# A change to a kernel

A Trainium2 kernel in Tile. Each change is traced through the code before it is run; then its result is given, and at the end why.

## The inputs

From the reference program:

~~~python
D_MODEL = 1024
BATCH = 1
SEQ = 512
DEPTH = 2
CHUNK = 64
Q_BLOCK = 128
MLA_HEADS = 8
Q_LORA = 384
KV_LORA = 256
QK_NOPE = 64
QK_ROPE = 32
V_HEAD = 64
ROPE_THETA = 10000.0
MLSTM_HEADS = 8
MLSTM_HEAD_DIM = 64
MLSTM_W = MLSTM_HEADS * MLSTM_HEAD_DIM
MLSTM_CONV = 4
D_FF = 2816
FFN_CONV = 3
MLA_W = MLA_HEADS * V_HEAD
IN_SIZES = (Q_LORA, KV_LORA, QK_ROPE,
            MLSTM_W, MLSTM_W, MLSTM_W, MLSTM_W,
            MLSTM_HEADS, MLSTM_HEADS,
            D_MODEL, D_MODEL)
IN_COLS = sum(IN_SIZES)
CTX_LEN = 256
GRID_W = 64
N_MIXERS = 2
N_HEADS = 16
N_KV_HEADS = 4
HEAD_DIM = D_MODEL // N_HEADS
KV_GROUP = N_HEADS // N_KV_HEADS
ROPE_PAIRS_PER_AXIS = HEAD_DIM // 4
CONV_WIDTH = 31
CONV_PAD = CONV_WIDTH // 2
D_FF_2 = (((8 * D_MODEL + 2) // 3 + 255) // 256) * 256
N_CONV_LAYERS = (DEPTH + N_MIXERS - 1) // N_MIXERS
N_ATTN_LAYERS = DEPTH // N_MIXERS
N_MOD = 6
EPS = 1e-6
_drawn_inputs = setup_inputs
def setup_inputs(seed=0):
    out = dict(first_inputs(seed))
    for name, value in second_inputs(seed + 1).items():
        if name != "x":
            out[name + "_2"] = value
    return out
def setup_inputs(seed=0):
    import zlib
    import numpy as np
    out = dict(_drawn_inputs(seed))
    spreads = {}
    factors = {'norm_mix_w': 8.0,
     'q_norm_w': 8.0,
     'kv_norm_w': 8.0,
     'mlstm_conv_b': 43.517,
     'mlstm_head_norm_w': 8.0,
     'norm_ffn_w': 5.924,
     'ffn_conv_b': 6.013,
     'final_norm_w': 2.758,
     'conv_b_pw1_2': 27.241,
     'conv_b_dw_2': 8.0,
     'conv_ln_g_2': 13.242,
     'conv_ln_b_2': 64.0,
     'conv_b_pw2_2': 54.486,
     'attn_q_g_2': 8.0,
     'attn_k_g_2': 8.0,
     'b_mod_2': 3.123}
    for name, (base, spread) in spreads.items():
        noise = np.random.default_rng([zlib.crc32(name.encode()), seed]).standard_normal(out[name].shape)
        drawn = base * np.exp(spread * noise) if base else spread * noise
        out[name] = __import__('jax').numpy.asarray(drawn.astype(out[name].dtype))
    for name, factor in factors.items():
        out[name] = (out[name] * factor).astype(out[name].dtype)
    return out
~~~

## The kernel

This version passes the check below. Parts that the changes do not touch are left out, as marked.

~~~python
from contextlib import ExitStack
import numpy as np
import concourse.bass as bass
import concourse.tile as tile
from concourse import mybir
F32 = mybir.dt.float32
F32R = mybir.dt.float32r
I32 = mybir.dt.int32
AF = mybir.ActivationFunctionType
ALU = mybir.AluOpType
AX = mybir.AxisListType
PSUM = bass.MemoryType.PSUM
DRAM = bass.MemoryType.DRAM
D = 1024
T = 512
TC = 256
KD = 8
FF = 2816
EPS = 1e-6
NEG = -1e30
_CONST = {}
def _constants():
    parts = []
    def put(name, a):
        a = np.asarray(a, np.float32)
        assert a.shape[0] == 128
        a = a.reshape(128, -1)
        o = sum(p.shape[1] for p in parts)
        _CONST[name] = (o, a.shape[1])
        parts.append(a)
# ... lines 31 to 46 left out
CONSTS = _constants()
class Stream:
    def __init__(self, n, c):
        self.n = n
        self.c = c
        self.x = None
        self.xd = None
        self.halves = [slice(i, i + 256) for i in range(0, n, 256)]
class Squares:
    def __init__(self, net, st, pe=False):
        self.net = net
        self.st = st
        self.pe = pe
        self.begun = set()
        self.count = {}
        self.psum = {}
        self.done = {}
        self.acc = None if pe else net.st(st, "acc", "acc")
    def ones(self, pt, src, n, first, last):
        g = n // 128
        m = 128 // g
        for i in range(g):
            self.net.nc.tensor.matmul(
                pt[m * i:m * i + m], lhsT=self.net.ones[:, :m], rhs=src[:, i * 128:(i + 1) * 128], start=first, stop=last,
            )
    def add(self, sl, src, square=True):
        nc = self.net.nc
        w = sl.stop - sl.start
        if self.pe:
            c = self.count.get(sl.start, 0)
            if c == 0:
                self.psum[sl.start] = self.net.ps(128, "nrm", "nm")
            sq = src
            if square:
# ... lines 81 to 93 left out
    def total(self, sl):
        if self.pe:
            return self.psum[sl.start]
        blocks = range(sl.start, sl.stop, 128)
        pt = self.net.ps(2 * len(blocks), "nrm", "nm")
        for i, b in enumerate(blocks):
            self.net.nc.tensor.matmul(
                pt[:, 2 * i:2 * i + 2], lhsT=self.acc[:, b:b + 128], rhs=self.net.ones[:, 0:2], start=True, stop=True,
            )
        return pt
class Net:
    HP = 300
    def __init__(self, tc, a, out, stop=None):
        self.tc = tc
        self.nc = tc.nc
        self.a = a
        self.out = out
        self.stop = stop
        self.fillers = []
        self.npsum = 0
        self.dual = False
    def pool(self, stack, name, reuse="tile", **kw):
        return stack.enter_context(self.tc.tile_pool(name=name, bufs=1, reuse_waits=reuse, **kw))
    def open_tags(self, pool, tags):
        self.tag_pool.update({t: (pool, b) for t, b in tags.items()})
    def t(self, tag, name, shape=(128, 512), dt=F32):
        pool, bufs = self.tag_pool[tag]
        return pool.tile(list(shape), dt, name=name, tag=tag, bufs=bufs)
    def st(self, st, tag, name, dt=F32):
        return self.t(tag + st.c, name, (128, st.n), dt)
    def psum(self, **tags):
        self.pstack.close()
        self.npsum += 1
        self.pbufs = tags
        self.pp = self.pool(self.pstack, f"ps{self.npsum}", space=PSUM)
    def ps(self, n=512, name="pt", tag="pt"):
        return self.pp.tile([128, n], F32, name=name, tag=tag, bufs=self.pbufs[tag])
    def tiny(self, shape, name, bufs=6, dt=F32):
        return self.tp.tile(list(shape), dt, name=name, tag=name, bufs=bufs)
    def split(self, src, hi, lo):
        nc = self.nc
        nc.scalar.copy(hi, src)
        nc.vector.tensor_tensor(lo, src, hi.bitcast(F32), ALU.subtract)
    def spill(self, t, name):
        d = self.dp.tile(list(t.shape), F32, name=name)
        self.nc.sync.dma_start(out=d, in_=t)
        return d
    def reload(self, d, t):
        self.nc.sync.dma_start(out=t, in_=d)
        return t
    def load_x(self, st, k, sl, tag):
        t = self.t(tag, "xr", (128, sl.stop - sl.start))
        self.nc.sync.dma_start(out=t, in_=st.xd[k][:, sl])
        return t
    def spill_x(self, st, name):
        st.xd = [self.spill(t, f"{name}_{k}") for k, t in enumerate(st.x)]
    def wraw(self, src, k0, nk, c0, n, hp=None):
        t = self.wp.tile([128, nk, n], F32, name="wraw", tag="raw", bufs=self.nraw)
        with self.tc.high_priority(offset=self.HP if hp is None else hp):
            self.nc.sync.dma_start(
                out=t, in_=src[k0 * 128:(k0 + nk) * 128, c0:c0 + n].rearrange("(k p) n -> p k n", p=128)
            )
        return t
    def wsplit(self, raw, nk, n):
        hi = self.wp.tile([128, nk, n], F32R, name="whi", tag="whi", bufs=self.nw)
        lo = self.wp.tile([128, nk, n], F32R, name="wlo", tag="wlo", bufs=self.nw)
        with self.tc.high_priority(offset=self.HP):
            self.split(raw, hi, lo)
        return hi, lo
    def mm3(self, out, quads, first=True, last=True):
        n = len(quads)
        for i, (sh, sl, mh, ml) in enumerate(quads):
            for j, (x, y) in enumerate(((sh, mh), (sh, ml), (sl, mh))):
                self.nc.tensor.matmul(
                    out, lhsT=x, rhs=y,
                    start=first and i == 0 and j == 0, stop=last and i == n - 1 and j == 2,
                )
    def cols(self, src, k0, nk, c0, ncols, key=lambda m: m, raws=()):
        units = []
        for i, c in enumerate(range(0, ncols, 256)):
            w = min(256, ncols - c)
            box = list(raws[i:i + 1])
            def raw(c=c, w=w, box=box):
                if not box:
                    box.append(self.wraw(src, k0, nk, c0 + c, w))
                return box[0]
            for j in range(0, w, 128):
                units.append((
                    key((c + j) // 128),
                    lambda raw=raw, j=j: self.wsplit(raw()[:, :, j:j + 128], nk, 128),
                ))
        return units
    def mm(self, unit, act, sl, out, m=128):
        hi, lo = unit
        self.mm3(out, [(hi[:, k, :m], lo[:, k, :m], h[:, sl], l[:, sl]) for k, (h, l) in enumerate(zip(*act))])
    def outs(self, count, acts):
        res = [[] for _ in range(count)]
        for t, act in enumerate(acts):
            n = act[0][0].shape[-1]
            for j in range(count):
                if t == 0:
                    res[j].append(self.ps(n))
                else:
                    if j % 2 == 0:
                        pair = self.ps(n * min(2, count - j), "pq", "pq")
                    res[j].append(pair[:, n * (j % 2):n * (j % 2) + n])
        return res
# ... lines 201 to 211 left out
                        pt = self.ps(sl.stop - sl.start, "pt")
# ... lines 213 to 230 left out
    def fill(self, n=1):
        while n and self.fillers:
            try:
                next(self.fillers[0])
                n -= 1
            except StopIteration:
                self.fillers.pop(0)
    def finish(self, gen):
        while any(g is gen for g in self.fillers):
            self.fill()
    def setup(self, stack):
        nc, a = self.nc, self.a
        self.kp = self.pool(stack, "const")
        self.tp = self.pool(stack, "tiny")
        self.wp = self.pool(stack, "w")
        self.dp = self.pool(stack, "dram", reuse="pool", space=DRAM)
        self.gstack = stack.enter_context(ExitStack())
        self.gpool = self.pool(self.gstack, "psg", space=PSUM)
        self.pstack = stack.enter_context(ExitStack())
        self.psum(pt=6, nm=1)
        self.tag_pool = {}
        self.nraw = 2
        self.nw = 4
        cst = self.kp.tile([128, CONSTS.shape[1]], F32, name="cst")
        nc.sync.dma_start(out=cst, in_=a["consts"])
        self.k = {n: cst[:, o:o + w] for n, (o, w) in _CONST.items()}
        self.ident = self.k["ident"]
        self.ones = self.kp.tile([128, 128], F32, name="ones")
        nc.vector.memset(self.ones, 1.0)
        self.eps = self.kp.tile([128, 1], F32, name="eps")
        nc.vector.memset(self.eps, EPS)
    def vectors(self):
        nc, a = self.nc, self.a
        rows = []
        v1 = lambda ap: ap.rearrange("(r p) -> r p", p=128)
        def add(name, ap, n):
            rows.append((name, ap, n))
        add("c", a["c"].rearrange("b (r p) -> (b r) p", p=128), 8)
        add("c2", a["c_2"].rearrange("b (r p) -> (b r) p", p=128), 8)
        add("cc2", v1(a["c_ctx_2"]), 8)
        for l in range(2):
            add(f"ada_b{l}", v1(a["ada_b"][l]), 48)
            add(f"nmix{l}", v1(a["norm_mix_w"][l]), 8)
            add(f"qn{l}", v1(a["q_norm_w"][l]), 3)
            add(f"kvn{l}", v1(a["kv_norm_w"][l]), 2)
            add(f"mcw{l}", a["mlstm_conv_w"][l].rearrange("j (r p) -> (j r) p", p=128), 32)
            add(f"mcb{l}", v1(a["mlstm_conv_b"][l]), 8)
            add(f"hn{l}", v1(a["mlstm_head_norm_w"][l]), 4)
            add(f"nffn{l}", v1(a["norm_ffn_w"][l]), 8)
            add(f"fcw{l}", a["ffn_conv_w"][l].rearrange("j (r p) -> (j r) p", p=128), 132)
            add(f"fcb{l}", v1(a["ffn_conv_b"][l]), 44)
        add("fin", v1(a["final_norm_w"]), 8)
        for l in range(2):
            add(f"b_mod{l}", v1(a["b_mod_2"][l]), 48)
            add(f"ng{l}", a["norm_g_2"][l].rearrange("j (r p) -> (j r) p", p=128), 32)
        add("bpw1", v1(a["conv_b_pw1_2"][0]), 16)
        add("bdw", v1(a["conv_b_dw_2"][0]), 8)
        add("dww", a["conv_w_dw_2"][0].rearrange("j (r p) -> (j r) p", p=128), 248)
        add("lng", v1(a["conv_ln_g_2"][0]), 8)
        add("lnb", v1(a["conv_ln_b_2"][0]), 8)
        add("bpw2", v1(a["conv_b_pw2_2"][0]), 8)
        total = sum(n for _, _, n in rows)
        ng = -(-total // 128)
        vec = self.kp.tile([128, ng * 128], F32, name="vec")
        self.v = {}
        o = 0
        pieces = [[] for _ in range(ng)]
        for name, ap, n in rows:
            self.v[name] = vec[:, o:o + n]
            done = 0
            while done < n:
                g, r = divmod(o + done, 128)
                step = min(n - done, 128 - r)
                pieces[g].append((r, step, ap[done:done + step]))
                done += step
            o += n
        def load(g, tag=None):
            if tag:
                stage = self.t(tag, "vstage", (128, 128))
            else:
                stage = self.tp.tile([128, 128], F32, name="vstage", tag="scr", bufs=2)
            used = 0
            for r, step, ap in pieces[g]:
                nc.scalar.dma_start(out=stage[r:r + step], in_=ap)
                used = r + step
            pt = self.ps(128, "vt", "nm")
            nc.tensor.transpose(pt[:, :used], stage[:used], self.ident[:used, :used])
            nc.vector.tensor_copy(vec[:, g * 128:g * 128 + used], pt[:, :used])
        def rest(tag):
            for g in range(1, ng):
                load(g, tag)
                yield
        load(0)
        return rest
    def load_tokens(self, src, st, tag, acc, stage=None):
        nc = self.nc
        st.x = [self.st(st, tag, f"x{k}") for k in range(KD)]
        for tb in range(st.n // 128):
            if stage:
                t = self.t(stage, "xin", (128, D))
            else:
                t = self.wp.tile([128, D], F32, name="xin", tag="raw", bufs=self.nraw)
            nc.sync.dma_start(out=t, in_=src[tb * 128:(tb + 1) * 128, :])
            for q in range(2):
                pt = self.ps(512, "xt")
                for j in range(4):
                    nc.tensor.transpose(pt[:, j * 128:(j + 1) * 128], t[:, (q * 4 + j) * 128:(q * 4 + j + 1) * 128], self.ident)
                for j in range(4):
                    dst = st.x[q * 4 + j][:, tb * 128:(tb + 1) * 128]
                    if j % 2:
                        nc.scalar.copy(dst, pt[:, j * 128:(j + 1) * 128])
                    else:
                        nc.vector.tensor_copy(dst, pt[:, j * 128:(j + 1) * 128])
            if tb % 2:
                sl = slice(tb * 128 - 128, tb * 128 + 128)
                for k in range(KD):
                    acc.add(sl, st.x[k][:, sl])
                acc.done[sl.start] = self.rstd(acc, sl, D)
    def silu_cols(self, names):
        nc = self.nc
        t = self.kp.tile([128, KD, 32], F32, name="cs")
        nc.vector.memset(t, 0.0)
        for i, n in enumerate(names):
            nc.scalar.activation(t[:, :, i], self.v[n], AF.Silu)
        return t
    def gemv(self, src, bias, outs, sections, tag="gv"):
        nc = self.nc
        for s in sections:
            pt = self.gpool.tile([128, 256], F32, name="gv", tag="gv", bufs=1)
            for k in range(KD):
                for i in range(2):
                    w = self.t(tag + "w", "gvw")
                    c = s * 1024 + i * 512
                    nc.sync.dma_start(out=w, in_=src[k * 128:(k + 1) * 128, c:c + 512])
                    for j in range(2):
                        b = 64 * i + 32 * j
                        nc.tensor.matmul(
                            pt[b:b + 32], lhsT=self.cs[:, k], rhs=w[:, j * 256:(j + 1) * 256], start=k == 0, stop=k == KD - 1,
                        )
                yield
            e = self.t("s", "gve", (128, 256))
            nc.scalar.copy(e, pt)
            tr = self.gpool.tile([128, 256], F32, name="gt", tag="gv", bufs=1)
            for c in range(2):
                nc.tensor.transpose(tr[:, c * 128:(c + 1) * 128], e[:, c * 128:(c + 1) * 128], self.ident)
            trv = tr.rearrange("p (c j r) -> p j c r", c=2, j=4)
            for i, o in outs.items():
                nc.vector.tensor_tensor(
                    o[s].rearrange("p (j c) -> p j c", j=4), trv[:, :, :, i],
                    bias[:, s * 8:(s + 1) * 8].rearrange("p (j c) -> p j c", j=4), ALU.add,
                )
    def gemv1(self, src, bias, out, sections, tag="gv", width=512):
        nc = self.nc
        g = width // 128
        for s in sections:
            for c0 in range(0, 1024, width):
                acc = self.t(tag + "a", "gva", (128, width))
                for k in range(KD):
                    w = self.t(tag + "w", "gvw", (128, width))
                    c = s * 1024 + c0
                    nc.sync.dma_start(out=w, in_=src[k * 128:(k + 1) * 128, c:c + width])
                    if k == 0:
                        nc.vector.tensor_scalar(acc, w, self.cs[:, 0, 0:1], None, ALU.mult)
                    else:
                        nc.vector.scalar_tensor_tensor(acc, w, self.cs[:, k, 0:1], acc, ALU.mult, ALU.add)
                    if k % 2 or width == 1024:
                        yield
                if width == 1024:
                    pt = self.ps(2 * g, "gv")
                else:
                    pt = self.gpool.tile([128, 2 * g], F32, name="gv", tag="gv", bufs=1)
                for j in range(g):
                    nc.tensor.matmul(
                        pt[:, 2 * j:2 * j + 2], lhsT=acc[:, j * 128:(j + 1) * 128], rhs=self.ones[:, 0:2], start=True, stop=True,
                    )
                m = slice(c0 // 128, c0 // 128 + g)
                nc.vector.tensor_tensor(
                    out[s][:, m], pt.rearrange("p (j t) -> p j t", t=2)[:, :, 0], bias[:, s * 8:(s + 1) * 8][:, m], ALU.add,
                )
    def mod_tiles(self, name):
        return [self.kp.tile([128, 8], F32, name=f"{name}{s}") for s in range(6)]
    def start_gemv(self, g):
        self.fillers.append(g)
        return g
    def scale_cols(self, sc, w, name):
        t = self.tiny([128, KD], name, bufs=2)
        self.nc.vector.scalar_tensor_tensor(t, sc, 1.0, w, ALU.add, ALU.mult)
        return t
    def rstd(self, acc, sl, width):
        nc = self.nc
        if sl.start in acc.done:
            return acc.done[sl.start]
        pt = acc.total(sl)
        w = pt.shape[-1]
        r = self.tiny([128, 128], "rsm", bufs=2)[:, :w]
        nc.scalar.activation(r, pt, AF.Sqrt, bias=self.eps, scale=1.0 / width)
        nc.vector.reciprocal(r, r)
        return self.spread(acc.st, r, slice(0, sl.stop - sl.start), sl.stop - sl.start)
    def spread(self, st, r, sl, total):
        n = sl.stop - sl.start
        pb = self.ps(n, "nrb", "nm")
        rows = r.shape[-1] == 128
        m = 128 * 128 // total
        for i in range(n // 128):
            b = i + sl.start // 128
            if rows:
                lhsT, rhs = self.ident[:, m * b:m * b + 1].to_broadcast([128, 128]), r
            else:
                lhsT, rhs = r[:, 2 * b:2 * b + 1].to_broadcast([128, 128]), self.ident
            self.nc.tensor.matmul(pb[:, i * 128:(i + 1) * 128], lhsT=lhsT, rhs=rhs, start=True, stop=True)
        rb = self.t("s" + st.c, "rb", (128, n))
        self.nc.scalar.copy(rb, pb)
        return rb
    def new_h(self, st, tag="h"):
        h = [self.st(st, tag, "h", F32R) for _ in range(2 * KD)]
        return h[0::2], h[1::2]
    def norm_part(self, st, h, acc, sl, a, b):
        nc = self.nc
        r = self.rstd(acc, sl, D)
        w = sl.stop - sl.start
        for k in range(KD):
            u = self.t("s" + st.c, "u", (128, w))
            hi, lo = h[0][k][:, sl], h[1][k][:, sl]
            nc.vector.scalar_tensor_tensor(u, st.x[k][:, sl], a[:, k:k + 1], r, ALU.mult, ALU.mult)
            nc.scalar.activation(hi, u, AF.Identity, bias=b[:, k:k + 1])
            nc.vector.scalar_tensor_tensor(lo, u, b[:, k:k + 1], hi.bitcast(F32), ALU.add, ALU.subtract)
    def norm(self, st, acc, a, b):
        h, step = self.normer(st, a, b)
        for sl in st.halves:
            step(sl, acc)
        return h
    def normer(self, st, a, b):
        h = []
        def step(sl, acc):
            if not h:
                h.extend(self.new_h(st))
            self.norm_part(st, h, acc, sl, a, b)
        return h, step
    def attn_out(self, yp, sums, tag="y"):
        nc = self.nc
        inv = self.tiny([128, 2, 4], "sinv", bufs=2)
        nc.vector.reciprocal(inv, sums)
        rb = self.ps(512, "rb", "b")
        for b in range(4):
            for e in range(2):
                nc.tensor.matmul(
                    rb[64 * e:64 * e + 64, b * 128:(b + 1) * 128], lhsT=inv[:, e, b:b + 1].to_broadcast([128, 64]),
                    rhs=self.ident, start=True, stop=True,
                )
        y = self.t("yt", "y")
        nc.scalar.copy(y, rb)
        nc.vector.tensor_tensor(y, yp, y, ALU.mult)
        hi = self.t(tag, "yh", dt=F32R)
        lo = self.t(tag, "yl", dt=F32R)
        self.split(y, hi, lo)
        return hi, lo
class First(Net):
    def run(self, st, late):
        nc, a = self.nc, self.a
        rstack, gstack, mstack = ExitStack(), ExitStack(), ExitStack()
        self.open_tags(self.pool(rstack, "xf", side="right"), dict(x=8, f=8))
        self.open_tags(self.pool(gstack, "gv", side="right"), dict(gva=1, gvw=3))
        sstack = ExitStack()
        self.open_tags(self.pool(sstack, "first", side="right"), dict(gsa=2, gsw=9))
        acc = Squares(self, st, pe=True)
        self.load_tokens(a["x"][0], st, "x", acc, "gsw")
        self.cs = self.silu_cols(["c", "c2", "cc2"])
        mods = [self.mod_tiles(f"mod{l}") for l in range(2)]
        ada = (lambda sec: self.gemv(a["ada_w"][0], self.v["ada_b0"], {0: mods[0]}, sec),
               lambda sec: self.gemv1(a["ada_w"][1], self.v["ada_b1"], mods[1], sec))
        raws = []
        for k, _ in enumerate(zip(
            self.gemv1(a["ada_w"][0], self.v["ada_b0"], mods[0], (1,), "gs", 1024),
            self.gemv(a["ada_w"][0], self.v["ada_b0"], {0: mods[0]}, (0,), "gs"),
            strict=True,
        )):
            if k in (4, 5):
                raws.append(self.wraw(a["w_in"][0], 0, KD, 256 * len(raws), 256, 0))
        sstack.close()
        self.fillers.append(late("p"))
        self.open_tags(self.pool(mstack, "mix", side="right"), dict(yt=1, g=2, qT=4, p=3, kv8=2, kT=4))
        self.pos_tables()
        gen = [self.start_gemv(ada[0]((2, 3, 4, 5))), self.start_gemv(ada[1](range(6)))]
        self.second_gemv()
        self.kT = [[self.t("kT", f"kT{i}{j}", (96, 512), F32R) for j in range(2)] for i in range(2)]
        mix = lambda l: (self.scale_cols(mods[l][1], self.v[f"nmix{l}"], "acol"), mods[l][0])
        ffn = lambda l: (self.scale_cols(mods[l][4], self.v[f"nffn{l}"], "acol"), mods[l][3])
        h = self.norm(st, acc, *mix(0))
        if self.stop == "norm":
            st.x = [t.bitcast(F32) for t in h[0]]
        for l in range(2):
            if self.stop != "norm":
                h = self.mixer(l, st, h, mods[l][2], gen[l], lambda: self.normer(st, *ffn(l)), () if l else raws)
            if self.stop in ("norm", f"mixer{l}"):
                mstack.close()
                gstack.close()
                return rstack
            if l:
                mstack.close()
            else:
                self.finish(gen[1])
            nxt, step = self.final_normer(st) if l else self.normer(st, *mix(1))
            self.ffn(l, st, h, mods[l][5], step, self.open_ctx if l else None)
            h = nxt
            if self.stop == f"ffn{l}":
                if l == 0:
                    mstack.close()
                gstack.close()
                return rstack
        gstack.close()
        self.spill_x(st, "x1")
        self.h0 = h
        return rstack
    def final_normer(self, st):
        nc = self.nc
        cols = self.mod_cols(0, 0, 0)
        sq = Squares(self, st, pe=True)
        h, step = self.normer(st, *cols)
        def final(sl, acc):
            r = self.rstd(acc, sl, D)
            for k in range(KD):
                x = st.x[k][:, sl]
                nc.vector.scalar_tensor_tensor(x, x, self.v["fin"][:, k:k + 1], r, ALU.mult, ALU.mult)
                sq.add(sl, x)
            step(sl, sq)
        return h, final
    def start2(self, st, late):
        rstack, gstack = ExitStack(), ExitStack()
        self.open_tags(self.pool(rstack, "xf", side="right"), dict(x=8, f=8))
        self.open_tags(self.pool(gstack, "gv", side="right"), dict(gvw=3))
        for _ in late("s"):
            pass
        self.cs = self.silu_cols(["c", "c2", "cc2"])
        self.second_gemv()
        acc = Squares(self, st)
        self.load_tokens(self.a["x"][0], st, "x", acc)
        self.wide_psum()
        self.open_ctx()
        gstack.close()
        self.h0 = self.norm(st, acc, *self.mod_cols(0, 0, 0))
        self.spill_x(st, "x1")
        return rstack
    def wide_psum(self):
        for g in self.gen2:
            self.finish(g)
        self.pstack.close()
        self.gstack.close()
        self.psum(pt=4, pq=2, nm=2)
    def second_gemv(self):
        a = self.a
        self.mods2 = [[self.mod_tiles(f"m2{l}x"), self.mod_tiles(f"m2{l}c")] for l in range(2)]
        self.gen2 = [self.start_gemv(self.gemv(a["w_mod_2"][l], self.v[f"b_mod{l}"], {1: self.mods2[l][0], 2: self.mods2[l][1]}, range(6)))
                     for l in range(2)]
    def mod_cols(self, l, j, t):
        m = self.mods2[l][t]
        i = 0 if j == 0 else 3
        return self.scale_cols(m[i + 1], self.norm_g(l, 2 * j), f"acol{t}"), m[i]
    def norm_g(self, l, j):
        return self.v[f"ng{l}"][:, 8 * j:8 * j + 8]
    def pos_tables(self):
        nc, a = self.nc, self.a
        pi = self.kp.tile([128, 4], I32, name="posi")
        nc.scalar.dma_start(out=pi, in_=a["positions"].rearrange("o (b p) -> p (o b)", p=128))
        pf = self.kp.tile([128, 4], F32, name="posf")
        nc.vector.tensor_copy(pf, pi)
        ang = self.kp.tile([128, 4, 16], F32, name="ang")
        n = self.kp.tile([128, 4, 16], F32, name="angn")
        for b in range(4):
            nc.vector.tensor_scalar(ang[:, b], self.k["inv"], pf[:, b:b + 1], None, ALU.mult)
        magic = float(1.5 * 2 ** 23)
        tp = 2 * np.pi
        c1 = 6.28125
        c2 = float(np.round((tp - c1) * 2 ** 20) / 2 ** 20)
        c3 = float(np.float32(tp - c1 - c2))
        nc.vector.tensor_scalar(n, ang, float(1 / tp), magic, ALU.mult, ALU.add)
        nc.vector.tensor_scalar(n, n, magic, None, ALU.subtract)
        for c in (c1, c2, c3):
            nc.vector.scalar_tensor_tensor(ang, n, -c, ang, ALU.mult, ALU.add)
        self.sin = self.kp.tile([128, 4, 16], F32, name="sin")
        self.cos = self.kp.tile([128, 4, 16], F32, name="cos")
        nc.scalar.activation(self.sin, ang, AF.Sin)
        nc.scalar.activation(self.cos, ang, AF.Sin, scale=0.5)
        nc.vector.tensor_tensor(self.cos, self.cos, self.cos, ALU.mult)
        nc.vector.tensor_scalar(self.cos, self.cos, -2.0, 1.0, ALU.mult, ALU.add)
    def rope(self, x, heads, tb=None):
        nc = self.nc
        bs = slice(0, 4) if tb is None else slice(tb, tb + 1)
        nb = bs.stop - bs.start
        x1, x2 = x[:, :, :, 0:16], x[:, :, :, 16:32]
        shp = [128, nb, heads, 16]
        cos = self.cos[:, bs, None, :].to_broadcast(shp)
        sin = self.sin[:, bs, None, :].to_broadcast(shp)
        t = self.tiny([128, 4] + shp[1:], "scr", bufs=2)
        nc.vector.tensor_tensor(t[:, 0], x1, cos, ALU.mult)
        nc.gpsimd.tensor_tensor(t[:, 1], x2, sin, ALU.mult)
        nc.vector.tensor_tensor(t[:, 2], x2, cos, ALU.mult)
        nc.gpsimd.tensor_tensor(t[:, 3], x1, sin, ALU.mult)
        nc.vector.tensor_tensor(x1, t[:, 0], t[:, 1], ALU.subtract)
        nc.vector.tensor_tensor(x2, t[:, 2], t[:, 3], ALU.add)
    def mixer(self, l, st, h, gate, gen, nxt, raws):
        nc, a = self.nc, self.a
        hh, hl = h
        w_in = a["w_in"][l]
        acts = [h]
        self.spill_x(st, f"xd{l}")
        parts = [(0, sl) for sl in st.halves]
        cq, ckv, acc = [], [], {}
        def ev_c(lst, nm, wname, tag):
            def f(m, t, sl, pt):
                sq = self.t("s", "sq")
                nc.scalar.activation(sq, pt, AF.Square)
                if m:
                    nc.vector.tensor_tensor(sq, sq, acc[nm], ALU.add)
                acc[nm] = sq
                w = self.v[f"{wname}{l}"][:, m:m + 1]
                hi = self.t(tag, nm + "h", dt=F32R)
                lo = self.t(tag, nm + "l", dt=F32R)
                nc.scalar.activation(hi, pt, AF.Copy, scale=w)
                nc.vector.scalar_tensor_tensor(lo, pt, w, hi.bitcast(F32), ALU.mult, ALU.subtract)
                lst.append((hi, lo))
            return f
        rst = {}
        def rms_tok(nm, width, scale):
            pt = self.ps(8, "st", "nm")
            for tb in range(4):
                nc.tensor.matmul(
                    pt[:, 2 * tb:2 * tb + 2], lhsT=acc[nm][:, tb * 128:(tb + 1) * 128], rhs=self.ones[:, 0:2],
                    start=True, stop=True,
                )
            r = self.tiny([128, 8], "r" + nm, bufs=2)
            nc.scalar.activation(r, pt, AF.Sqrt, bias=self.eps, scale=1.0 / width)
            nc.vector.reciprocal(r, r)
            if scale is not None:
                nc.vector.tensor_scalar(r, r, scale, None, ALU.mult)
            rst[nm] = r
        ev_q, ev_k = ev_c(cq, "cq", "qn", "f"), ev_c(ckv, "ck", "kvn", "y")
        self.gemm(
            self.cols(w_in, 0, KD, 0, 640, raws=raws), acts,
            lambda m, *r: ev_q(m, *r) if m < 3 else ev_k(m - 3, *r), parts, lead=4,
        )
        rms_tok("cq", 384, float(96 ** -0.5))
        rms_tok("ck", 256, None)
        raw = self.wp.tile([128, KD, 96], F32, name="wmisc", tag="raw", bufs=self.nraw)
        with self.tc.high_priority(offset=self.HP):
            for o, c0 in ((0, 640), (32, 2720), (64, 2728)):
                nc.sync.dma_start(out=raw[:, :, o:o + 32], in_=w_in[:, c0:c0 + 32].rearrange("(k p) n -> p k n", p=128))
        unit = self.wsplit(raw, KD, 96)
        misc = self.ps()
        self.mm(unit, h, slice(0, T), misc[:96], m=96)
        krt = self.t("p", "krt", (32, 512))
        nc.scalar.copy(krt, misc[0:32])
        gb = self.tiny([8, 2], "gateb", bufs=2)
        nc.scalar.dma_start(out=gb, in_=a["mlstm_gate_b"][l].rearrange("(g h) -> h g", g=2))
        gates = []
        for i in range(2):
            r = self.t("s", "grow", (8, 512))
            nc.scalar.activation(r, misc[32 + 32 * i:40 + 32 * i], AF.Identity, bias=gb[:, i:i + 1])
            gates.append(self.spill(r, f"grow{l}{i}"))
        pt = self.ps(128, "krp", "nm")
        for tb in range(4):
            nc.tensor.transpose(pt[:, tb * 32:(tb + 1) * 32], krt[:, tb * 128:(tb + 1) * 128], self.ident[:32, :32])
        krk = self.t("p", "krk", (128, 4, 1, 32))
        nc.scalar.copy(krk.rearrange("p b o r -> p (b o r)"), pt)
        self.rope(krk, 1)
        pt = self.ps(512, "krp", "nm")
        for tb in range(4):
            nc.tensor.transpose(pt[:32, tb * 128:(tb + 1) * 128], krk[:, tb, 0, :], self.ident)
        krs = self.t("p", "krs", (96, 512))
        nc.scalar.copy(krs[64:96], pt[:32])
        for i in range(2):
            kh, kl = self.kT[i]
            nc.scalar.copy(kh[64:96], krs[64:96])
            nc.vector.tensor_tensor(kl[64:96], krs[64:96], kh[64:96].bitcast(F32), ALU.subtract)
        qt, kvt = [], []
        w_uq, w_ukv = a["w_uq"][l], a["w_ukv"][l]
        for g in range(2):
            raw = self.wraw(w_uq, 0, 3, g * 384, 384)
            u0 = self.wsplit(raw[:, 0:2], 2, 384)
# ... lines 709 to 731 left out
        self.psum(pt=2, a=2, b=2, c=1)
        ym = self.mla(qt, kvt)
        pm, gm, gl = [], [], []
        def ev_spill(lst, nm, func):
            def f(m, _, sl, pt):
                t = self.t("g", nm)
                nc.scalar.activation(t, pt, func)
                lst.append(self.spill(t, f"{nm}{l}_{m}"))
            return f
        def br(wsrc, ys, evac, **kw):
            self.gemm(self.cols(wsrc, 0, len(ys), 0, D), [([y[0] for y in ys], [y[1] for y in ys])], evac, **kw)
        def proj(c0, n, evac):
            self.gemm(self.cols(w_in, 0, KD, c0, n), acts, evac)
        proj(2736, D, ev_spill(gm, "gm", AF.Sigmoid))
        qk = []
        def ev_qk(m, t, sl, pt):
            w = lambda j: self.v[f"mcw{l}"][:, 8 * j + m:8 * j + m + 1]
            o = self.t("x", "qk")
            nc.scalar.activation(o, pt, AF.Identity, scale=w(3), bias=self.v[f"mcb{l}"][:, m:m + 1])
            for j in (2, 1, 0):
                d = 3 - j
                nc.vector.scalar_tensor_tensor(o[:, d:], pt[:, :T - d], w(j), o[:, d:], ALU.mult, ALU.add)
            nc.scalar.activation(o, o, AF.Silu)
            qk.append(o)
# ... lines 756 to 782 left out
        else:
            self.psum(pt=6, nm=1)
            self.finish(gen)
        hn, step = nxt()
        mg = []
        mlo = [self.t("kv8", "mlo", (128, 4, 512), F32R) for _ in range(2)]
        def ev_bl(m, t, sl, pt):
            g1 = self.reload(gm[m], self.t("qT", "rg"))
            p1 = self.reload(pm[m], self.t("qT", "rp"))
            g2 = self.reload(gl[m], self.t("qT", "rl"))
            nc.gpsimd.tensor_tensor(g1, g1, p1, ALU.mult)
            nc.vector.tensor_tensor(g2, pt, g2, ALU.mult)
            nc.vector.tensor_tensor(g2, g2, g1, ALU.add)
            hi = self.t("f", "mh", dt=F32R)
            lo = mlo[m // 4][:, m % 4]
            self.split(g2, hi, lo)
            mg.append((hi, lo))
        br(a["w_br_mlstm"][l], yl, ev_bl)
        st.x = [self.reload(d, self.t("x", "x")) for d in st.xd]
        acc = Squares(self, st)
        def ev_x(m, t, sl, pt):
            x = st.x[m][:, sl]
            nc.vector.scalar_tensor_tensor(x, pt, gate[:, m:m + 1], x, ALU.mult, ALU.add)
            acc.add(sl, x)
        br(a["w_out"][l], mg, ev_x, parts=parts, tail=4, done=lambda t, sl: step(sl, acc))
        return hn
    def mla(self, qt, kvt):
# ... lines 810 to 856 left out
        def values(j, pr, pts, yp):
            kv, hg = kvt[j // 2], 2 * (j % 2)
            c0, nkb = pr * 256, 2 * pr + 2
            for kb in range(nkb):
                f = 0 if kb < nkb - 1 else 128
                for e in range(2):
                    v0 = (hg + e) * 128 + 64
                    nc.tensor.matmul(
                        yp[64 * e:64 * e + 64, c0 + f:c0 + 256], lhsT=kv[:, kb, v0:v0 + 64],
                        rhs=pts[e][kb // 2][:, kb % 2, f:256],
                        start=kb == 0, stop=kb == nkb - 1, skip_group_check=True,
                    )
# ... lines 869 to 878 left out
                def ready(j=j, pr=pr, pts=pts, sums=sums):
                    if pr == 0:
                        self.yp = self.ps(512, "yp", "c")
                    values(j, pr, pts, self.yp)
                    if pr:
                        out.append(self.attn_out(self.yp, sums))
        ready()
        return out
    def mlstm(self, l, gates, qk, vx, so):
# ... lines 888 to 896 left out
        bb = self.t("qT", "bb", (8, 4, 128))
        ch = lambda t, c: t.rearrange("p (c n) -> p c n", c=4)[:, c]
        one = self.ones[:8, :]
        for c in range(4):
# ... lines 901 to 924 left out
        pt = self.ps(64, "gw", "b")
# ... lines 926 to 930 left out
        dr = self.dp.tile([3, 8, 512], F32, name=f"rows{l}")
        dd = self.dp.tile([8, 4], F32, name=f"decd{l}")
# ... lines 933 to 1020 left out
        return out
    def ffn(self, l, st, h, gate, step, between=None):
        nc, a = self.nc, self.a
        up, down = a["ffn_w_up"][l], a["ffn_w_down"][l]
        xs = st.x
        parts = [(0, sl) for sl in st.halves]
        acc = None
        for g0, gn in ((0, 6), (6, 8), (14, 8)):
            acts, held = [], {}
            def conv(m, pt, name):
                w = lambda j: self.v[f"fcw{l}"][:, 44 * j + m:44 * j + m + 1]
                o = self.t("s", name)
                nc.scalar.activation(o, pt, AF.Identity, scale=w(2), bias=self.v[f"fcb{l}"][:, m:m + 1])
                for j in (1, 0):
                    d = 2 - j
                    nc.vector.scalar_tensor_tensor(o[:, d:], pt[:, :T - d], w(j), o[:, d:], ALU.mult, ALU.add)
                return o
            def ev_up(key, t, sl, pt):
                kind, m = key
                if kind == "a":
                    g = held[m] = conv(m, pt, "ga")
                    nc.scalar.activation(g, g, AF.Gelu_apprx_tanh)
                    return
                v = conv(22 + m, pt, "va")
                g = held.pop(m)
                nc.vector.tensor_tensor(g, g, v, ALU.mult)
                hi = self.t("f", "fh", dt=F32R)
                lo = self.t("y", "fl", dt=F32R)
                self.split(g, hi, lo)
                acts.append((hi, lo))
            ua = self.cols(up, 0, KD, g0 * 128, gn * 128, lambda m: ("a", g0 + m))
            uv = self.cols(up, 0, KD, FF + g0 * 128, gn * 128, lambda m: ("v", g0 + m))
            units = [u for pair in zip(ua, uv) for u in pair]
            self.gemm(units, [h], ev_up, parts, lead=0 if g0 else 4)
            last = g0 + gn == 22
            if between and g0 == 6:
                between()
            if last:
                acc = Squares(self, st)
            def ev_down(m, t, sl, pt):
                x = xs[m][:, sl]
                nc.vector.scalar_tensor_tensor(x, pt, gate[:, m:m + 1], x, ALU.mult, ALU.add)
                if last:
                    acc.add(sl, x)
            self.gemm(
                self.cols(down, g0, gn, 0, D), [([t[0] for t in acts], [t[1] for t in acts])], ev_down, parts,
                tail=4 if last else 0, done=lambda t, sl: step(sl, acc),
            )
class Second(First):
    GROUPS = ((8, 8, 8, 4, 4, 4, 4, 4), (5, 5, 5, 5, 5, 5, 6, 8))
    def open_ctx(self):
        self.cstack = ExitStack()
        self.open_tags(self.pool(self.cstack, "c"), dict(hc=16, yc=8, sc=4, accc=1, xrc=4))
        self.ctx = Stream(TC, "c")
        acc = Squares(self, self.ctx)
        self.load_tokens(self.a["ctx_2"][0], self.ctx, "y", acc)
        self.hc0 = self.norm(self.ctx, acc, *self.mod_cols(0, 0, 1))
        self.spill_x(self.ctx, "cx")
        self.conv_weights()
    def run2(self, st, rstack):
        ctx = self.ctx
        streams = [st, ctx]
        wide = [(0, sl) for sl in st.halves]
        col = lambda l, i, t, j: self.post_col(self.mods2[l][t][i], self.norm_g(l, j), t)
        yc = self.conv_in(ctx, self.hc0, self.GROUPS[0])
        hc = self.layer_norm(ctx, *yc, self.new_h(ctx))
# ... lines 1087 to 1092 left out
        self.layer_norm(st, *yx, (hx[0::2], hx[1::2]))
        hc_, step = self.poster(ctx, col(0, 2, 1, 1), self.mod_cols(0, 1, 1), "xr")
        self.conv_out(ctx, hc, None, step)
        self.spill_x(ctx, "x01c")
        hx_, step = self.poster(st, col(0, 2, 0, 1), self.mod_cols(0, 1, 0), "xr")
        ys = self.conv_out(st, (hx[0::2], hx[1::2]), wide, step)
        hstack.close()
        if self.stop == "conv":
# ... lines 1101 to 1103 left out
        self.spill_x(st, "x01")
        nxt = [self.poster(s, col(0, 5, t, 3), self.mod_cols(1, 0, t), "xr") for t, s in enumerate(streams)]
        self.swiglu(0, streams, [hx_, hc_], [(1, slice(0, TC))] + wide, [n[1] for n in nxt], "a")
        self.spill_x(st, "x02")
        xstack.close()
# ... lines 1109 to 1111 left out
        at = Attention(self, st)
        nx = self.poster(st, col(1, 2, 0, 1), self.mod_cols(1, 1, 0), "xr", "h2")
        at.run([n[0] for n in nxt], self.cstack)
        xstack = ExitStack()
        self.open_tags(self.pool(xstack, "end", side="right"), dict(xr=6, h2=16))
# ... lines 1117 to 1121 left out
        end = col(1, 5, 0, 3)
        def finish(ys, sl, acc):
            self.residual(st, ys, acc, end, sl, "xr")
            if not self.stop:
                self.store(ys, sl)
        st.x = self.swiglu(1, [st], [nx[0]], wide, [finish], "h")[0]
        return xstack
    def post_col(self, gate, g, t):
        c = self.tiny([128, KD], f"pcol{t}", bufs=2)
        self.nc.vector.tensor_tensor(c, gate, g, ALU.mult)
        return c
    def residual(self, st, ys, acc, col, sl, tag, acc2=None):
        nc = self.nc
        r = self.rstd(acc, sl, D)
        for k in range(KD):
            xr = self.load_x(st, k, sl, tag)
            y = ys[k][:, sl]
            nc.vector.scalar_tensor_tensor(y, y, col[:, k:k + 1], r, ALU.mult, ALU.mult)
            nc.vector.tensor_tensor(y, y, xr, ALU.add)
            if acc2:
                acc2.add(sl, y)
    def poster(self, st, col, mod, tag, htag="h"):
        h = []
        sq = []
        def step(ys, sl, acc):
            if not h:
                h.extend(self.new_h(st, htag))
                sq.append(Squares(self, st, pe=True))
                st.x = ys
            if self.stop in ("conv", "attn"):
                return
            self.residual(st, ys, acc, col, sl, tag + st.c, sq[0])
            self.norm_part(st, h, sq[0], sl, *mod)
        return h, step
    def conv_weights(self):
        nc = self.nc
        wdw = self.a["conv_w_dw_2"][0]
        self.wt = self.kp.tile([128, 32, 8], F32, name="wt")
        pt = self.ps(256, "wtp", "nm")
        for q in range(8):
            wre = self.t("s", "wre", (8, 4, 4, 32))
# ... lines 1163 to 1171 left out
    def conv_in(self, s, h, groups):
# ... lines 1173 to 1179 left out
        tile_ = lambda shape, nm, bufs: cp.tile(shape, F32, name=nm, tag=nm, bufs=bufs)
        dr = self.dp.tile([KD, 128, n + 32], F32, name=f"ud{s.c}")
        ys, held = [], {}
        sums = Squares(self, s, pe=True)
        def taps(i, u):
# ... lines 1185 to 1209 left out
            else:
                w = lambda t: self.v["dww"][:, 8 * t + i:8 * t + i + 1]
                nc.scalar.activation(y, u[:, 4 * g_:4 * g_ + n], AF.Identity, scale=w(4 * g_), bias=bias)
                for t in range(4 * g_ + 1, 31):
# ... lines 1214 to 1217 left out
        def ev(key, t, sl, pt):
# ... lines 1219 to 1230 left out
            taps(i, u)
        ua = self.cols(w1, 0, KD, 0, D, lambda m: ("a", m))
        ug = self.cols(w1, 0, KD, D, D, lambda m: ("g", m))
        self.gemm([u for pair in zip(ua, ug) for u in pair], [h], ev, group=2)
        stack.close()
        return ys, sums
    def layer_norm(self, s, ys, sums, h):
# ... lines 1238 to 1241 left out
        for sl in s.halves:
# ... lines 1243 to 1253 left out
        return h
    def conv_out(self, s, h, parts, step):
        ys = [None] * KD
        acc = Squares(self, s)
        def ev(m, t, sl, pt):
            if ys[m] is None:
                ys[m] = self.st(s, "y", "y2")
            y = ys[m][:, sl]
            self.nc.scalar.activation(y, pt, AF.Identity, bias=self.v["bpw2"][:, m:m + 1])
            acc.add(sl, y)
        self.gemm(
            self.cols(self.a["conv_w_pw2_2"][0], 0, KD, 0, D), [h], ev, parts, tail=4 if parts else 0,
            done=lambda t, sl: step(ys, sl, acc),
        )
        if not parts:
            step(ys, slice(0, s.n), acc)
        return ys
    def swiglu(self, l, streams, hs, parts, steps, tag):
# ... lines 1272 to 1280 left out
        for g0, gn in ((0, 4), (4, 6), (10, 6), (16, 6)):
            acts = [([], []) for _ in streams]
            held = {}
            def ev_up(key, t, sl, pt):
# ... lines 1285 to 1296 left out
                acts[t][1].append(lo)
            ua = self.cols(w1, 0, KD, g0 * 128, gn * 128, lambda m: ("a", m))
            uv = self.cols(w3, 0, KD, g0 * 128, gn * 128, lambda m: ("v", m))
            self.gemm([u for pair in zip(ua, uv) for u in pair], hs, ev_up, parts, lead=4 if first else 0, group=2)
            last = g0 + gn == 22
            if last:
                accs = [Squares(self, s) for s in streams]
            def ev_down(m, t, sl, pt):
                if first:
                    ys[t][m] = self.st(streams[t], "y", "fy")
                    nc.scalar.copy(ys[t][m], pt)
                    return
                y = ys[t][m][:, sl]
                nc.vector.tensor_tensor(y, y, pt, ALU.add)
                if last:
                    accs[t].add(sl, y)
            self.gemm(
                self.cols(w2, g0, gn, 0, D), acts, ev_down, parts, tail=4 if last else 0,
                done=lambda t, sl: steps[t](ys[t], sl, accs[t]),
            )
            first = False
# ... lines 1318 to 1332 left out
class Attention:
    def __init__(self, net, st):
        self.n = net
        self.st = st
        nc, a, kp = net.nc, net.a, net.kp
        self.gq = kp.tile([128, 2, 64], F32, name="gqk")
        for i, nm in enumerate(("attn_q_g_2", "attn_k_g_2")):
            nc.sync.dma_start(out=self.gq[:, i], in_=a[nm].to_broadcast([128, 64]))
        self.ktok = [None] * 6
        self.vtok = [None] * 6
    def tables(self):
# ... lines 1344 to 1348 left out
        for i in range(2):
            g = self.gq[:, i].rearrange("p (i e) -> p e i", e=2)
            row = []
            for e, tr, nm in ((0, cos, "c0"), (1, sin, "s1"), (0, sin, "s0"), (1, cos, "c1")):
                t = net.t("tab", f"{nm}{i}", (128, 4, 32))
                nc.gpsimd.tensor_tensor(t, tr, g[:, e, None, :].to_broadcast([128, 4, 32]), ALU.mult)
                row.append(t)
# ... lines 1356 to 1369 left out
    def head_rstd(self, pt, heads, r, scale=None):
        n = self.n
        nc = n.nc
        sq = n.t("s", "hsq", (128, heads * 64))
        nc.scalar.activation(sq, pt, AF.Square)
        nc.vector.tensor_reduce(r, sq.rearrange("p (h e) -> p h e", h=heads), AX.X, ALU.add)
        nc.scalar.activation(r, r, AF.Sqrt, bias=n.eps, scale=1.0 / 64)
        nc.vector.reciprocal(r, r)
        if scale is not None:
            nc.vector.tensor_scalar(r, r, scale, None, ALU.mult)
# ... lines 1380 to 1424 left out
    def run(self, hs, cstack):
# ... lines 1426 to 1456 left out
        def prep(j, kk):
            kv = j // 2
            if j % 2 == 0:
                kk = [n.t("kk", nm, (128, 768), F32R) for nm in ("kkh", "kkl")]
                for o, w in ((0, 4), (4, 2)):
                    pt = n.ps(w * 128, "kp", "b")
# ... lines 1463 to 1505 left out
        def values(j, pr, pts, yp):
            kv = j // 2
            for kb in range(6):
                for e in range(2):
                    nc.tensor.matmul(yp[64 * e:64 * e + 64, pr * 256:pr * 256 + 256], lhsT=self.vtok[kb][:, kv * 64:kv * 64 + 64],
                                     rhs=pts[e][:, kb], start=kb == 0, stop=kb == 5)
# ... lines 1512 to 1523 left out
                def ready(j=j, pr=pr, pts=pts, sums=sums):
                    if pr == 0:
                        self.yp = n.ps(512, "yp", "c")
                    values(j, pr, pts, self.yp)
                    if pr:
                        ys.append(n.attn_out(self.yp, sums, "h"))
        ready()
        n.psum(pt=6, nm=2)
        self.ys = ys
        stack.close()
    def out(self, parts, step):
        n = self.n
        nc, ys = n.nc, self.ys
        out = [None] * KD
        acc = Squares(n, self.st)
        def ev(m, t, sl, pt):
            if out[m] is None:
                out[m] = n.t("y", "y2")
            y = out[m][:, sl]
            nc.scalar.copy(y, pt)
            acc.add(sl, y)
        n.gemm(
            n.cols(n.a["attn_wo_2"][0], 0, KD, 0, D), [([y[0] for y in ys], [y[1] for y in ys])], ev, parts, tail=4,
            done=lambda t, sl: step(out, sl, acc),
        )
        return out
# ... lines 1550 to 1566 left out
_INS = [
# ... lines 1568 to 1574 left out
def kernel(**inputs):
# ... lines 1576 to 1581 left out
    for n, v in given.items():
        arrays[f"in_{n}_dram"] = v
        aps[n] = nc.dram_tensor(f"in_{n}_dram", v.shape, mybir.dt.from_np(v.dtype), kind="ExternalInput").ap()
    out = nc.dram_tensor("out_0_dram", (1, T, D), F32, kind="ExternalOutput").ap()
# ... lines 1586 to 1590 left out
~~~

## The check

Each version is built for the chip and then run in the instruction-level simulator with its race detector on. The run must end, and the outputs must be finite and agree with the reference within bounds. A version can fail by a data race, a semaphore race, a deadlock, NaN or inf, wrong values, a read of memory that it has not written, or a refusal by the build. The simulator fills memory that was never written with NaN and refuses most reads of bytes that still belong to an earlier tile. Tile gives a tile its slot at its first write; tiles of one tag take their slots in the order in which the code first writes them, while other ready work may be reordered; a deadlock over slots is found when the kernel is built.

## Change 1, to the kernel above

~~~diff
--- before.py
+++ after.py
@@ -455,16 +455,18 @@
             nc.scalar.activation(hi, u, AF.Identity, bias=b[:, k:k + 1])
             nc.vector.scalar_tensor_tensor(lo, u, b[:, k:k + 1], hi.bitcast(F32), ALU.add, ALU.subtract)
     def norm(self, st, acc, a, b):
-        h, step = self.normer(st, a, b)
+        h, step = self.normer(st, lambda: (a, b))
         for sl in st.halves:
             step(sl, acc)
         return h
-    def normer(self, st, a, b):
+    def normer(self, st, cols):
         h = []
+        ab = []
         def step(sl, acc):
             if not h:
                 h.extend(self.new_h(st))
-            self.norm_part(st, h, acc, sl, a, b)
+                ab.extend(cols())
+            self.norm_part(st, h, acc, sl, *ab)
         return h, step
     def attn_out(self, yp, sums, tag="y"):
         nc = self.nc
@@ -510,7 +512,7 @@
         self.fillers.append(late("p"))
         self.open_tags(self.pool(mstack, "mix", side="right"), dict(yt=1, g=2, qT=4, p=3, kv8=2, kT=4))
         self.pos_tables()
-        gen = [self.start_gemv(ada[0]((2, 3, 4, 5))), self.start_gemv(ada[1](range(6)))]
+        gen = [self.start_gemv(ada[0]((2, 3, 4, 5))), ada[1](range(6))]
         self.second_gemv()
         self.kT = [[self.t("kT", f"kT{i}{j}", (96, 512), F32R) for j in range(2)] for i in range(2)]
         mix = lambda l: (self.scale_cols(mods[l][1], self.v[f"nmix{l}"], "acol"), mods[l][0])
@@ -520,7 +522,7 @@
             st.x = [t.bitcast(F32) for t in h[0]]
         for l in range(2):
             if self.stop != "norm":
-                h = self.mixer(l, st, h, mods[l][2], gen[l], lambda: self.normer(st, *ffn(l)), () if l else raws)
+                h = self.mixer(l, st, h, mods[l][2], gen[l], lambda: self.normer(st, lambda: ffn(l)), () if l else raws)
             if self.stop in ("norm", f"mixer{l}"):
                 mstack.close()
                 gstack.close()
@@ -528,8 +530,8 @@
             if l:
                 mstack.close()
             else:
-                self.finish(gen[1])
-            nxt, step = self.final_normer(st) if l else self.normer(st, *mix(1))
+                self.fillers.insert(0, gen[1])
+            nxt, step = self.final_normer(st) if l else self.normer(st, lambda: self.finish(gen[1]) or mix(1))
             self.ffn(l, st, h, mods[l][5], step, self.open_ctx if l else None)
             h = nxt
             if self.stop == f"ffn{l}":
@@ -545,7 +547,7 @@
         nc = self.nc
         cols = self.mod_cols(0, 0, 0)
         sq = Squares(self, st, pe=True)
-        h, step = self.normer(st, *cols)
+        h, step = self.normer(st, lambda: cols)
         def final(sl, acc):
             r = self.rstd(acc, sl, D)
             for k in range(KD):
~~~

### Trace

1. The diff, in order.
   - `norm`: passes `lambda: (a, b)` to `normer`.
   - `normer`: takes a callable and calls it in the first `step`, after `new_h`. This touches tag `h` and the tiny tag `acol`.
   - `run`: `gen[1]`, the layer 1 `gemv1`, is created but not appended to `self.fillers`. It uses `gva` (1 buffer), `gvw` (3) and the PSUM tag `gv` of `gpool` (1).
   - Mixer call: the `ffn(l)` columns become lazy.
   - After mixer 0: `self.finish(gen[1])` becomes `self.fillers.insert(0, gen[1])`. The layer 1 norm columns become `lambda: self.finish(gen[1]) or mix(1)`.
   - `final_normer`: its columns are wrapped in a lambda.

2. The lazy columns. `finish` has no return statement, so `None or mix(1)` gives the tuple from `mix(1)`, and `ab.extend` receives two tiles, as `norm_part(..., a, b)` wants. `lambda: ffn(l)` is called by `step` inside the mixer of the same trip, so `l` has not moved. `ab` is filled once, because `h` is non-empty afterwards. Operands and shapes (`[128, 8]` columns) are unchanged.

3. Are the layer 1 modulations written before `mix(1)` reads them? `mods[1][0]` and `mods[1][1]` are written by `gemv1` when it runs. The lambda calls `finish(gen[1])` before `scale_cols`, and `finish` loops while the generator object is still in `self.fillers`. It was inserted before `ffn` ran, so either it has been exhausted by then or `finish` drives it to the end. `step` is called from the gemm's `done`, not from inside a filler, so no generator is re-entered. No unwritten read follows here, and the later readers of `mods[1]` in trip l=1 come after it.

4. The new order of fillers. Before, the list was `late, gen[0], gen[1], gen2[0], gen2[1]`, each one exhausted before the next began. After, it is `late, gen[0], gen2[0], gen2[1]`, with `gen[1]` put in front after mixer 0. Can a `gen2` generator already be part-way through when that happens? `fill` reads:
   `next(self.fillers[0])`, `n -= 1`, and on `StopIteration` only `self.fillers.pop(0)`.
   The exhausted generator does not lower `n`, so the loop goes on and calls `next` on the following one. `finish(gen[0])` in mixer 0 therefore ends, when `gen[0]` is still listed, by popping `gen[0]` and advancing `gen2[0]` to its first yield. If `gen[0]` had already gone, the fill that popped it advanced `gen2[0]` too. Either way `gen2[0]` has started before the insertion.

5. What does a suspended `gemv` hold? Its code per section:
   `pt = self.gpool.tile([128, 256], F32, name="gv", tag="gv", bufs=1)`, then for k = 0..7 two `gvw` loads and four matmuls into `pt`, then `yield`. Only after k = 7 comes `nc.scalar.copy(e, pt)`.
   Every yield lies inside the k loop, after matmuls have written `pt` and before the copy reads it. So at each suspension the single `gv` slot belongs to a tile whose later accessors are not yet coded. After the first trip, k=0, fourteen `gvw` tiles, twenty-eight matmuls and the copy are outstanding. In a middle trip, k=3, eight `gvw` tiles are. At k=7 only the copy and what follows it are.

6. `gen[1]` is now traced from the front of the list, width 512, s = 0.
   - c0 = 0: `acc` takes the one `gva` slot. Eight `gvw` tiles are loaded in turn through 3 slots and consumed by `tensor_scalar` and seven `scalar_tensor_tensor`.
   - Then `pt = self.gpool.tile([128, 2 * g], F32, name="gv", tag="gv", bufs=1)` and matmuls write it. This first write needs the `gv` slot, still held by the `gen2[0]` tile until that tile's copy.
   - c0 = 512: a new `gva` tile. Its first write needs the old `acc` released, and the old `acc` is read by the blocked matmuls, so it waits.
   - The first three `gvw` tiles of c0 = 512 are loaded into the 3 slots. Tile 0's reader is the blocked `tensor_scalar`; tiles 1 and 2 wait behind it through `acc`.

7. Could reordering let `gen2[0]` finish its section first? Its remaining matmuls, for k+1 and on, read `gvw` tiles coded after all of `gen[1]`'s (6 × 2 × 8 = 96 tiles), since the inserted generator runs to its end before `fill` reaches `gen2[0]` again. Tiles of one tag are first written in code order, so those loads stand behind `gen[1]`'s fourth tile of c0 = 512, which has no slot. Other ready work may move, but these loads may not overtake.

8. The cycle closes: the `gen2[0]` copy of `pt` ← its remaining matmuls ← their `gvw` tiles ← `gen[1]`'s `gvw` tiles ← the second `gva` tile ← `gen[1]`'s matmuls ← the `gv` slot ← the `gen2[0]` copy. No engine timing enters; it is all slots, so the build would see it.

9. Which states at the insertion escape? `gemm` is left out, so the number of fills in mixer 0 is unseen. A suspension exactly at k = 7 would leave no `gvw` need for the held tile, only the copy into tag `s`, which might be scheduled early. Both `gen2` generators exhausted would also escape, which takes 2 × 6 × 8 = 96 yields after `late` and `gen[0]`'s 32. The old line `self.finish(gen[1])` after mixer 0 suggests that the fills there were not counted on to run that far. If `gen2[0]` is exhausted and `gen2[1]` has begun, the same cycle arises with `gen2[1]`.

10. Could wrong values come first? Each `gv` tile is its own tile and waits for its slot, so no accumulation group is overwritten by another. The interleaving shows as waiting, not as corruption.

11. Weighing. The lazy columns and the ordering of `mods[1]` hold. The fault is the insertion of `gen[1]` ahead of a `gemv` suspended with the sole `gv` slot in hand, together with `gvw` shared by both and the one `gva` slot that `gen[1]` uses. It is met when the slots are assigned, before any value is computed, for seven of the eight suspension points. The forecast is a deadlock over slots, with some doubt left by the unseen fill counts.

Verdict before the run: it deadlocks (chance of passing: 11 in 100).

### Result

The version deadlocked.

~~~text
DeadlockException: Deadlock detected!
Tile gv_5505 (needed by I-5506, InstMatmult from kernel.py::403) is waiting for a slot of tag 'gv' (without tag= or offset=, a tile's tag is its name) of pool 'psg' (bufs=1); all of that tag's slots are held by gv_5191.
Tile gva_5511 (needed by I-5514, InstTensorScalarPtr from kernel.py::393) is waiting for a slot of tag 'gva' (without tag= or offset=, a tile's tag is its name) of pool 'gv' (bufs=1); all of that tag's slots are held by gva_5444.
Tile gvw_5561 (needed by I-5562, InstDMACopy from kernel.py::391) is waiting for a slot of tag 'gvw' (without tag= or offset=, a tile's tag is its name) of pool 'gv' (bufs=3); all of that tag's slots are held by gvw_5512, gvw_5515, gvw_5558.
Tile whi_8025 (needed by I-8027, InstTensorCopy from kernel.py::135) is waiting for a slot of tag 'whi' (without tag= or offset=, a tile's tag is its name) of pool 'w' (bufs=4); all of that tag's slots are held by whi_7851, whi_7890, whi_7933, whi_7974.
Tile wraw_8427 (needed by I-8428, InstDMACopy from kernel.py::153) is waiting for a slot of tag 'raw' of pool 'w' (bufs=2); all of that tag's slots are held by wraw_8023, wraw_8033.
Tile pt_7937 (needed by I-7938, InstMatmult from kernel.py::167) is waiting for a slot of tag 'pt' (without tag= or offset=, a tile's tag is its name) of pool 'ps3' (bufs=6); all of that tag's slots are held by pt_7674, pt_7718, pt_7764, pt_7806, pt_7855, pt_7894.
If the tiles on a line above must be live at the same time, raise bufs= for their tag or give some of them another tag.
  line 1588, in kernel: with tile.TileContext(nc) as tc:
~~~

## Trying a fix

Steps 5 to 8 found it: gv_5191 is the suspended `gen2` accumulator, gv_5505 and gva_5511 are `gen[1]`'s blocked tiles, and gvw_5561 is its fourth load of the second half. The begun generator must finish first; position 1 lets it, keeping `gen[1]` next.

~~~diff
--- before.py
+++ after.py
@@ -531,5 +531,5 @@
                 mstack.close()
             else:
-                self.fillers.insert(0, gen[1])
+                self.fillers.insert(1, gen[1])
             nxt, step = self.final_normer(st) if l else self.normer(st, lambda: self.finish(gen[1]) or mix(1))
             self.ffn(l, st, h, mods[l][5], step, self.open_ctx if l else None)
~~~

Only the head of the list can be part-way through, so it ends before `gen[1]` starts, and an empty list still accepts the insertion. The lazy `finish(gen[1])` drains both in order before `mix(1)`. The remaining risk is the rest of a `gemv` coded inside the last down projection, where its `gve` needs a slot of `s` whose count is left out. Earlier fillers shared `s` too, so a pass is likely. Chance of passing: 86 in 100.

The patched version passed the check.

The run confirms that letting the list's head end first clears the cycle, and that no second fault was hidden behind it; the patched version was not run on a chip. The patch cures the fault. It gives up some of the earliness of `gen[1]`: the whole head `gemv` must end, not just its open section, so more may be left to the lazy `finish`. The guess about tag `s`, whose count is left out, met no failure.

## Why change 1 failed

The first half of the deciding rule is stated under "The check", and the message bears out the rest: tiles of a tag are first written in code order, and a slot is free only after its tile's last accessor. In the original kernel the order of `self.fillers` protected these lines: `gen[1]` stood before `gen2`, and `self.finish(gen[1])` ended it.

On a chip. The build stops while the instructions are being ordered, so no program exists and nothing reaches a chip.

The trace in hindsight. The forecast was right. Steps 5 to 8 decided it, and they hold, as do their counts: fourteen tiles and twenty-eight matmuls after k=0, eight tiles after k=3, and 96 `gvw` tiles in `gen[1]`.

Steps 3, 4 and 9 rested on left-out lines: where `gemm` calls `done` and `fill`, and the branch that guards `self.finish(gen)`. Step 9's reading of the old `self.finish(gen[1])` was a guess. The result settles that doubt: at the insertion a begun `gemv` still held the `gv` slot. The patched version also supports step 3, since the lazy columns stand in it unchanged.

To carry over. When a change alters the order in which generators are drained, check what each one holds at its yields: a generator suspended while it holds the last slot of a tag can deadlock with another put ahead of it that needs that tag, if the held tile's remaining work needs tiles of a second tag that both use, since those tiles are first written in code order.
